# A change to a kernel

A Trainium2 kernel in Tile. Each change is traced through the code before it is run; then its result is given, and at the end why.

## The inputs

From the reference program:

~~~python
D_MODEL = 1024
BATCH = 1
SEQ = 2048
DEPTH = 1
EPS = 1e-6
CONV_WIDTH = 4
MIX_WIDTH = 2 * D_MODEL
ATT_HEAD_DIM = 64
ATT_WIDTH = MIX_WIDTH // 4
ATT_HEADS = ATT_WIDTH // ATT_HEAD_DIM
Q_BLOCK = 128
SSD_HEAD_DIM = 64
SSD_WIDTH = MIX_WIDTH // 2
SSD_HEADS = SSD_WIDTH // SSD_HEAD_DIM
SSD_GROUPS = 2
SSD_STATE = 128
SSD_CHUNK = 128
SSD_CONV_DIM = SSD_WIDTH + 2 * SSD_GROUPS * SSD_STATE
DT_MIN = 0.001
DT_MAX = 0.1
LRU_WIDTH = MIX_WIDTH // 4
LRU_BLOCKS = 8
LRU_BLOCK_DIM = LRU_WIDTH // LRU_BLOCKS
LRU_C = 8.0
IN_SIZES = (ATT_WIDTH, ATT_WIDTH, ATT_WIDTH, ATT_WIDTH, ATT_HEADS,
            SSD_WIDTH, SSD_CONV_DIM, SSD_HEADS,
            LRU_WIDTH, LRU_WIDTH)
D_IN = sum(IN_SIZES)
kernel_name = 'hymba_fox_ssd_rglru_hybrid'
_drawn_inputs = setup_inputs
def setup_inputs(seed: int = 0) -> dict:
    key = jax.random.key(seed)
    ks = jax.random.split(key, 24)
    f32 = jnp.float32
    L = DEPTH
    nrm = lambda k, s: jax.random.normal(k, s, f32)
    x = nrm(ks[0], (BATCH, SEQ, D_MODEL))
    norm_g = 1.0 + 0.05 * nrm(ks[1], (L, D_MODEL))
    w_in = nrm(ks[2], (L, D_MODEL, D_IN)) * D_MODEL ** -0.5
    q_norm_g = 1.0 + 0.05 * nrm(ks[3], (L, ATT_HEAD_DIM))
    k_norm_g = 1.0 + 0.05 * nrm(ks[4], (L, ATT_HEAD_DIM))
    forget_b = jax.random.uniform(ks[5], (L, ATT_HEADS), f32, minval=1.0, maxval=4.0)
    ssd_conv_w = nrm(ks[6], (L, CONV_WIDTH, SSD_CONV_DIM)) * CONV_WIDTH ** -0.5
    ssd_conv_b = 0.02 * nrm(ks[7], (L, SSD_CONV_DIM))
    dt0 = jnp.exp(jax.random.uniform(ks[8], (L, SSD_HEADS), f32) * (math.log(DT_MAX) - math.log(DT_MIN)) + math.log(DT_MIN))
    ssd_dt_bias = dt0 + jnp.log(-jnp.expm1(-dt0))
    ssd_a_log = jnp.log(jax.random.uniform(ks[9], (L, SSD_HEADS), f32, minval=1.0, maxval=16.0))
    ssd_d = 1.0 + 0.1 * nrm(ks[10], (L, SSD_HEADS))
    ssd_norm_g = 1.0 + 0.05 * nrm(ks[11], (L, SSD_WIDTH))
    lru_conv_w = nrm(ks[12], (L, CONV_WIDTH, LRU_WIDTH)) * CONV_WIDTH ** -0.5
    lru_conv_b = 0.02 * nrm(ks[13], (L, LRU_WIDTH))
    lru_w_a = nrm(ks[14], (L, LRU_BLOCKS, LRU_BLOCK_DIM, LRU_BLOCK_DIM)) * LRU_BLOCK_DIM ** -0.5
    lru_b_a = 0.02 * nrm(ks[15], (L, LRU_WIDTH))
    lru_w_x = nrm(ks[16], (L, LRU_BLOCKS, LRU_BLOCK_DIM, LRU_BLOCK_DIM)) * LRU_BLOCK_DIM ** -0.5
    lru_b_x = 0.02 * nrm(ks[17], (L, LRU_WIDTH))
    a_pow_c = jax.random.uniform(ks[18], (L, LRU_WIDTH), f32, minval=0.9, maxval=0.999)
    s = a_pow_c ** (1.0 / LRU_C)
    lru_lambda = jnp.log(s) - jnp.log1p(-s)
    w_out = nrm(ks[19], (L, MIX_WIDTH, D_MODEL)) * MIX_WIDTH ** -0.5
    return {'x': x, 'norm_g': norm_g, 'w_in': w_in, 'q_norm_g': q_norm_g, 'k_norm_g': k_norm_g,
            'forget_b': forget_b, 'ssd_conv_w': ssd_conv_w, 'ssd_conv_b': ssd_conv_b,
            'ssd_dt_bias': ssd_dt_bias, 'ssd_a_log': ssd_a_log, 'ssd_d': ssd_d,
            'ssd_norm_g': ssd_norm_g, 'lru_conv_w': lru_conv_w, 'lru_conv_b': lru_conv_b,
            'lru_w_a': lru_w_a, 'lru_b_a': lru_b_a, 'lru_w_x': lru_w_x, 'lru_b_x': lru_b_x,
            'lru_lambda': lru_lambda, 'w_out': w_out}
def setup_inputs(seed=0):
    import zlib
    import numpy as np
    out = dict(_drawn_inputs(seed))
    spreads = {}
    factors = {'q_norm_g': 8.0, 'k_norm_g': 8.0, 'ssd_conv_b': 3.497, 'lru_b_a': 64.0, 'lru_b_x': 52.417}
    for name, (base, spread) in spreads.items():
        noise = np.random.default_rng([zlib.crc32(name.encode()), seed]).standard_normal(out[name].shape)
        drawn = base * np.exp(spread * noise) if base else spread * noise
        out[name] = jnp.asarray(drawn.astype(out[name].dtype))
    for name, factor in factors.items():
        out[name] = (out[name] * factor).astype(out[name].dtype)
    return out
~~~

## The kernel

This version passes the check below. Parts that the changes do not touch are left out, as marked.

~~~python
from contextlib import ExitStack
import concourse.bass as bass
import concourse.tile as tile
from concourse import mybir
from concourse.masks import make_identity
from concourse._compat import with_exitstack
F32 = mybir.dt.float32
F32R = mybir.dt.float32r
I32 = mybir.dt.int32
BF16 = mybir.dt.bfloat16
AF = mybir.ActivationFunctionType
ALU = mybir.AluOpType
AX = mybir.AxisListType
PSUM = bass.MemoryType.PSUM
DRAM = bass.MemoryType.DRAM
P = 128
S = 2048
D = 1024
NT = S // P
KD = D // P
EPS = 1e-6
# ... lines 22 to 28 stand in the diff
HP = 700
AHEAD = 1
NDV = 3
UP, DOWN = (0, 1, 2, 3, 4, 5, 6, 7), (7, 6, 5, 4, 3, 2, 1, 0)
ORD = (DOWN,) + (UP,) * 6 + (DOWN,)
XB = 8
GM = 1
PB = (2, 3, 2, 1)
@with_exitstack
def hybrid_block(ctx, tc, x, norm_g, w_in, q_norm_g, k_norm_g, forget_b, ssd_conv_w, ssd_conv_b,
                 ssd_dt_bias, ssd_a_log, ssd_d, ssd_norm_g, lru_conv_w, lru_conv_b, lru_w_a,
                 lru_b_a, lru_w_x, lru_b_x, lru_lambda, w_out, out):
    nc = tc.nc
    def tpool(**kw):
        if kw.get("space") is not DRAM:
            kw["reuse_waits"] = "tile"
        return tc.tile_pool(**kw)
    V, A, G, T = nc.vector, nc.scalar, nc.gpsimd, nc.tensor
    dma = nc.sync.dma_start
# ... lines 48 to 51 left out
    cp = ctx.enter_context(tpool(name="const", bufs=1))
    am = ctx.enter_context(tpool(name="am", bufs=4))
# ... lines 54 to 56 left out
    qk_d = {(w, u, p): dram(f"{w}{u}_d{p}", [P, S])
# ... lines 58 to 65 left out
    acs_d = dram("acs_d", [NT, 16, P])
    c_d = dram("c_d", [8, NT, P])
# ... lines 68 to 70 left out
    def ctile(name, shape, dt=F32):
        return cp.tile(shape, dt, name=name, tag=name)
    ident = ctile("ident", [P, P])
    make_identity(nc, ident)
    ones = ctile("ones", [P, P])
    V.memset(ones, 1.0)
    tri = ctile("tri", [P, P])
    G.affine_select(out=tri, in_=ones, pattern=[[1, P]], compare_op=ALU.is_ge, fill=0.0,
                    base=0, channel_multiplier=-1)
    drow = ctile("drow", [P, 16])
    G.dma_start(drow, ssd_d[0:1, :].partition_broadcast(P))
    NV = 102
    cv = ctile("cv", [P, NV])
    ngc = ctile("ngc", [P, 8])
# ... lines 85 to 95 stand in the diff
        i1 = pool.tile([P, n], I32, name=f"{tag}_i", tag="rs_i")
        t = pool.tile([P, n], F32, name=f"{tag}_t", tag="rs_t")
        V.tensor_scalar(i1, v.bitcast(I32), 1, None, op0=ALU.logical_shift_right)
        V.tensor_scalar(y.bitcast(I32), i1, -1.0, float(0x5F3759DF), op0=ALU.mult, op1=ALU.add)
        for _ in range(3):
            V.tensor_tensor(t, y, v, op=ALU.mult)
            V.scalar_tensor_tensor(t, t, -0.5, y, op0=ALU.mult, op1=ALU.mult)
            V.scalar_tensor_tensor(y, t, 1.5, y, op0=ALU.add, op1=ALU.mult)
    def rsqrt1(pool, y, v, scale, tag):
        t = pool.tile([P, 1], F32, name=f"{tag}_t", tag="rs_t1")
        h = pool.tile([P, 1], F32, name=f"{tag}_h", tag="rs_h1")
        A.activation(t, v, AF.Sqrt, scale=scale, bias=eps)
        V.tensor_scalar(h, v, 0.5 * scale, 0.5 * EPS, op0=ALU.mult, op1=ALU.add)
        V.reciprocal(y, t)
        V.scalar_tensor_tensor(t, y, h, y, op0=ALU.mult, op1=ALU.mult)
        V.scalar_tensor_tensor(y, t, -1.5, y, op0=ALU.add, op1=ALU.mult)
    def softplus(pool, y, xin, shape, tag):
        def tmp(nm):
            return pool.tile(shape, F32, name=f"{tag}_{nm}", tag=f"sp_{nm}")
        ax, e, d, z2, p = tmp("a"), tmp("e"), tmp("d"), tmp("z"), tmp("p")
        V.scalar_tensor_tensor(ax, xin, -1.0, xin, op0=ALU.mult, op1=ALU.max)
        A.activation(e, ax, AF.Tanh, scale=1.0 / 16.0)
        V.tensor_scalar(d, e, 1.0, None, op0=ALU.add)
        V.reciprocal(d, d)
        V.tensor_scalar(e, e, -1.0, 1.0, op0=ALU.mult, op1=ALU.add)
        V.tensor_tensor(e, e, d, op=ALU.mult)
        for _ in range(3):
            V.tensor_tensor(e, e, e, op=ALU.mult)
        V.tensor_scalar(d, e, 2.0, None, op0=ALU.add)
        V.reciprocal(d, d)
        V.tensor_tensor(e, e, d, op=ALU.mult)
        V.tensor_tensor(z2, e, e, op=ALU.mult)
        V.tensor_scalar(p, z2, 1.0 / 19.0, None, op0=ALU.mult)
        for k in (17, 15, 13, 11, 9, 7, 5, 3):
            V.scalar_tensor_tensor(p, p, 1.0 / k, z2, op0=ALU.add, op1=ALU.mult)
        V.scalar_tensor_tensor(p, p, 1.0, e, op0=ALU.add, op1=ALU.mult)
        V.tensor_scalar(ax, xin, 0.0, None, op0=ALU.max)
        V.scalar_tensor_tensor(y, p, 2.0, ax, op0=ALU.mult, op1=ALU.add)
    pb = ExitStack()
    up = pb.enter_context(tpool(name="up", bufs=1))
    psY = pb.enter_context(tpool(name="psY", bufs=3, space=PSUM))
    pst = pb.enter_context(tpool(name="pst", bufs=2, space=PSUM))
    psj = pb.enter_context(tpool(name="psj", bufs=3, space=PSUM))
    wrp = pb.enter_context(tpool(name="wrp", bufs=4))
    wp = pb.enter_context(tpool(name="wp", bufs=NSL))
    uh, ul = [], []
    for tb in range(4):
        uh.append([up.tile([P, 512], F32R, name=f"uh{tb}_{k}", tag=f"uh{tb}_{k}")
                   for k in range(KD)])
# ... lines 145 to 151 stand in the diff
        wh, wl = [], []
        for k in range(KD):
            raw = rawp.tile([P, n], F32, name=f"wr{i}_{k}", tag="wr")
            h = wp.tile([P, n], F32R, name=f"wh{i}_{k}", tag="wh")
            l = wp.tile([P, n], F32R, name=f"wl{i}_{k}", tag="wl")
            o = 0
            for c, w in cols:
                dma(raw[:, o:o + w], w_in[k * P:(k + 1) * P, c:c + w])
                o += w
            A.copy(h, raw)
            eng.tensor_tensor(l, raw, h.bitcast(F32), op=ALU.subtract)
            wh.append(h)
            wl.append(l)
        return wh, wl, n
    rtx = ExitStack()
    rtp = rtx.enter_context(tpool(name="rtp", bufs=2, side="right"))
    with tpool(name="p0", bufs=2) as p0, tpool(name="p01", bufs=1) as p01, \
            tpool(name="px", bufs=XB) as px:
        xts = {}
        def load_x(t):
            xts[t] = px.tile([P, D], F32, name=f"xt{t}", tag="xt")
            dma(xts[t], xf[t * P:(t + 1) * P, :])
        ngr = p01.tile([8, P], F32, name="ngr")
        G.dma_start(ngr[0:8, :], norm_g[0].rearrange("(k p) -> k p", p=P))
# ... lines 176 to 199 left out
        for nm, src in (("qg", q_norm_g), ("kg", k_norm_g)):
# ... lines 201 to 207 left out
        def c1(name, i=0):
            j = CV[name] + i
            return cv[:, j:j + 1]
        def norm_x(tb):
            ss = p0.tile([P, 4], F32, name=f"ss{tb}", tag="ss")
            rs = p0.tile([P, 4], F32, name=f"rs{tb}", tag="rs")
            for i in range(4):
                t = tb * 4 + i
                sq = p01.tile([P, D], BF16, name=f"sq{t}", tag="sq")
# ... lines 217 to 232 left out
        for tb in range(4):
            if tb + AHEAD < 4:
                norm_x(tb + AHEAD)
            for k in range(KD):
                pt, tag = ((psY, "Y"), (pst, "pt"))[(tb * KD + k) % 5 % 2]
                pt = pt.tile([P, 512], F32, name=f"pu{tb}_{k}", tag=tag)
# ... lines 239 to 257 left out
    def proj_tok(w, t, name):
        wh, wl, n = w
        ps = psj.tile([P, 512], F32, name=name, tag="pj")
        h, l, sl = uh[t // 4], ul[t // 4], slice(t % 4 * P, t % 4 * P + P)
        for k in range(KD):
            T.matmul(ps[:, 0:n], h[k][:, sl], wh[k], start=(k == 0), stop=False)
            T.matmul(ps[:, 0:n], h[k][:, sl], wl[k], start=False, stop=False)
            T.matmul(ps[:, 0:n], l[k][:, sl], wh[k], start=False, stop=(k == KD - 1))
        return ps
    def proj_tok2(w, t2, name, space=None):
        wh, wl, n = w
        pp, tag = space or (psj, "pj")
        ps = pp.tile([P, 2, 256], F32, name=name, tag=tag)
        for i in range(2):
            t = t2 * 2 + i
            h, l, sl = uh[t // 4], ul[t // 4], slice(t % 4 * P, t % 4 * P + P)
            for k in range(KD):
                T.matmul(ps[:, i, :], h[k][:, sl], wh[k], start=(k == 0), stop=False)
                T.matmul(ps[:, i, :], h[k][:, sl], wl[k], start=False, stop=False)
                T.matmul(ps[:, i, :], l[k][:, sl], wh[k], start=False, stop=(k == KD - 1))
        return ps
    def proj_ch(w, m, tb, name):
        wh, wl, n = w
        ps = psj.tile([P, 512], F32, name=name, tag="pj")
        ms = slice(m * P, m * P + P)
        for k in range(KD):
            T.matmul(ps, wh[k][:, ms], uh[tb][k], start=(k == 0), stop=False)
# ... lines 285 to 297 stand in the diff
                       for i in range(2)]
            else:
                pss = [proj_tok2(w, t2, f"pvz{p}_{t2}")]
            m = 2 // len(pss)
            for j, ps in enumerate(pss):
                ii = slice(j * m, j * m + m)
                pv = ps[:, :, 0:P].rearrange("p i (h d) -> p i h d", d=64)
                A.activation(vs[:, ii, :, 0:64], pv, AF.Copy, scale=0.5)
                V.scalar_tensor_tensor(vs[:, ii, :, 64:128], pv, 0.5,
                                       vs[:, ii, :, 0:64].bitcast(F32), op0=ALU.mult,
                                       op1=ALU.subtract)
                th = (ap1 if p else pool).tile([P, m, P], F32, name=f"th{p}_{t2}_{j}",
                                               tag="sqq")
                A.activation(th, ps[:, :, P:2 * P], AF.Tanh, scale=0.5)
                V.scalar_tensor_tensor(zt[:, ii, :], th, 1.0, ps[:, :, P:2 * P], op0=ALU.add,
                                       op1=ALU.mult)
                if p == 0:
                    V.tensor_copy(etot[:, t2 * 2 + j, 0:8], ps[:, 0, 256:264])
                    V.tensor_copy(dt[:, t2 * 2 + j, :], ps[:, 0, 264:280])
            rr = slice(t2 * 256, t2 * 256 + 256)
            dma(v_d[p][rr].rearrange("(i p) h c -> p i (h c)", p=P),
                vs.bitcast(F32).rearrange("p i h c -> p i (h c)"))
            dma(za_d[p][rr, :].rearrange("(i p) c -> p i c", p=P), zt)
    def conv(pool, ps, prev, wname, bname, m, nm, ntile, acc, tag="", rtp=None):
# ... lines 322 to 327 left out
        A.activation(acc, rt[:, 3:515], AF.Identity, scale=c1(wname, 3 * ntile + m),
                     bias=c1(bname, m))
# ... lines 330 to 334 left out
    g0 = g0x.enter_context(tpool(name="g0", bufs=2))
    with tpool(name="cvp", bufs=2) as pool, tpool(name="cl", bufs=1) as cl:
        for gq in range(6):
# ... lines 338 to 344 left out
            w = weights([(C_X + gq * 256, 256)]) if gq else wx0
            prev = [None, None]
            for tb in range(4):
                for mm in range(2):
                    m = gq * 2 + mm
                    nm = f"x{m}_{tb}"
                    ps = proj_ch(w, mm, tb, f"px{nm}")
                    acc = pool.tile([P, 512], F32, name=f"acc{nm}", tag="acc")
                    prev[mm] = conv(pool, ps, prev[mm], "cw", "cb", m, nm, 12, acc, str(mm), rtp)
                    th = pool.tile([P, 512], F32, name=f"thx{nm}", tag="thx")
                    A.activation(th, acc, AF.Tanh)
                    V.scalar_tensor_tensor(acc, th, 1.0, acc, op0=ALU.add, op1=ALU.mult)
                    ts = slice(tb * 512, tb * 512 + 512)
                    if m >= 8:
                        dma((bt_d if m < 10 else ct_d)[m % 2][:, ts], acc)
                    if m < 10:
                        pt = pst.tile([P, 4, P], F32, name=f"ptx{nm}", tag="pt")
                        for i in range(4):
                            T.transpose(pt[:, i, :], acc[:, i * P:(i + 1) * P], ident)
                        st = pool.tile([P, 4, P], F32, name=f"st{nm}", tag="stx")
                        A.copy(st, pt)
                        if m < 8:
                            dst = xs_d[m // 4][ts, (m % 4) * P:(m % 4 + 1) * P]
                        else:
# ... lines 369 to 374 stand in the diff
        fgb = g1.tile([P, 8], F32, name="fgb")
        G.dma_start(dtb, ssd_dt_bias[0:1, :].partition_broadcast(P))
        G.dma_start(alg, ssd_a_log[0:1, :].partition_broadcast(P))
        G.dma_start(fgb, forget_b[0:1, :].partition_broadcast(P))
        xd = g1.tile([P, NT, 16], F32, name="xd")
        V.tensor_tensor(xd, dt, dtb.unsqueeze(1).broadcast_to([P, NT, 16]),
                        op=ALU.add)
        fx = g1.tile([P, NT, 8], F32, name="fx")
        V.tensor_tensor(fx, etot[:, :, 0:8], fgb.unsqueeze(1).broadcast_to([P, NT, 8]),
                        op=ALU.add)
        softplus(g1, dt.rearrange("p a b -> p (a b)"), xd.rearrange("p a b -> p (a b)"),
                 [P, 256], "spd")
        A.activation(alg, alg, AF.Exp)
        V.tensor_scalar(alg, alg, -1.0, None, op0=ALU.mult)
# ... lines 389 to 398 stand in the diff
        A.activation(etot.rearrange("p a b -> p (a b)"), pa[:, 0:256], AF.Exp)
        V.tensor_tensor(dec.rearrange("p a b -> p (a b)"), pa[:, 0:256], acs2,
                        op=ALU.subtract)
        A.activation(dec, dec, AF.Exp)
        V.tensor_tensor(dec, dec, dt, op=ALU.mult)
        ar = g1.tile([P, 2, P], F32, name="ar")
        for h in range(2):
            pq = psY.tile([P, 512], F32, name=f"par{h}", tag="Y")
            T.transpose(pq[:, 0:P], acs2[:, h * P:(h + 1) * P], ident)
            V.tensor_copy(ar[:, h, :], pq[:, 0:P])
        dma(acs_d.rearrange("(h c) e l -> (c e) h l", h=2), ar)
        fx2 = fx.rearrange("p a b -> p (a b)")
        V.tensor_scalar(fx2, fx2, -1.0, None, op0=ALU.mult)
        lf = g1.tile([P, P], F32, name="lf")
        softplus(g1, lf, fx2, [P, P], "spf")
        V.tensor_scalar(lf, lf, -1.0, None, op0=ALU.mult)
        pc = psY.tile([P, 512], F32, name="pc", tag="Y")
        T.matmul(pc[:, 0:P], tri, lf, start=True, stop=True)
        cc = g1.tile([P, NT, 8], F32, name="cc")
        V.tensor_copy(cc.rearrange("p a b -> p (a b)"), pc[:, 0:P])
        pc = psY.tile([P, 512], F32, name="pc2", tag="Y")
        T.matmul(pc[:, 0:P], ones, lf, start=True, stop=True)
        tt = g1.tile([P, NT, 8], F32, name="tt")
        V.tensor_copy(tt.rearrange("p a b -> p (a b)"), pc[:, 0:P])
        for t in range(1, NT):
            V.tensor_tensor(cc[:, t, :], cc[:, t, :], tt[:, t - 1, :], op=ALU.add)
            if t < NT - 1:
                V.tensor_tensor(tt[:, t, :], tt[:, t, :], tt[:, t - 1, :], op=ALU.add)
        pq = psY.tile([P, 512], F32, name="pct", tag="Y")
        T.transpose(pq[:, 0:P], cc.rearrange("p a b -> p (a b)"), ident)
        cr = g1.tile([P, P], F32, name="cr")
# ... lines 430 to 436 stand in the diff
        HB = 1024
        for m in range(4):
            w = weights([(C_XL + m * P, P), (C_ZL + m * P, P)], eng=G)
            prev = [None]
            for nm, src in (("a", lru_w_a), ("x", lru_w_x)):
                wh = lp1.tile([P, P], F32R, name=f"bdh{nm}{m}", tag=f"bdh{nm}")
                wl = lp1.tile([P, P], F32R, name=f"bdl{nm}{m}", tag=f"bdl{nm}")
                wt = lp1.tile([P, P], F32, name=f"bd{nm}{m}", tag="bd")
                G.memset(wt, 0.0)
                for b in range(2):
                    dma(wt[b * 64:b * 64 + 64, b * 64:b * 64 + 64], src[0, 2 * m + b])
                G.tensor_copy(wh, wt)
                G.tensor_tensor(wl, wt, wh.bitcast(F32), op=ALU.subtract)
                wbd[nm, m] = wh, wl
            XC, RA, MM, ZZ, xp = {}, {}, {}, {}, {}
            hcol = [None]
            def part(tb):
                return tb // 2, slice(tb % 2 * 512, tb % 2 * 512 + 512), f"l{m}_{tb}"
            def stage_x(tb):
                hb, sl, nm = part(tb)
                if tb % 2 == 0:
                    XC[hb] = pool.tile([P, HB], F32, name=f"XC{m}_{hb}", tag="XC")
                ps = proj_ch(w, 0, tb, f"pl{nm}")
                prev[0] = conv(pool, ps, prev[0], "lw", "lb", m, nm, 4, XC[hb][:, sl])
                xh = lxs.tile([P, 512], F32R, name=f"xh{nm}", tag="xh")
                xl = lxs.tile([P, 512], F32R, name=f"xl{nm}", tag="xl")
# ... lines 463 to 465 left out
            def stage_z(tb):
                hb, sl, nm = part(tb)
# ... lines 468 to 479 left out
            def stage_g(tb):
                hb, sl, nm = part(tb)
# ... lines 482 to 484 left out
                xc, ra, mm, zz = XC[hb], RA[hb], MM[hb], ZZ[hb]
                xh, xl = xp.pop(tb)
                def gate(k):
                    wh, wl = wbd[k, m]
                    pg = pst.tile([P, 512], F32, name=f"pg{k}{nm}", tag="pt")
# ... lines 490 to 501 left out
                t2 = pool.tile([P, 512], F32, name=f"tt{nm}", tag="t1")
# ... lines 503 to 511 left out
                V.tensor_tensor(xc, xc, mm, op=ALU.mult)
                V.tensor_tensor_scan(mm, ra, xc, 0.0 if hcol[0] is None else hcol[0],
                                     op0=ALU.mult, op1=ALU.add)
# ... lines 515 to 517 left out
                dma(lr_d[m][:, hb * HB:(hb + 1) * HB], zz)
            for st in LORD.split():
                {"x": stage_x, "z": stage_z, "g": stage_g}[st[0]](int(st[1]))
    with tpool(name="zp", bufs=2, side="right") as pool, tpool(name="g1", bufs=1, side="right") as g1:
        for gq in range(4):
            if gq == GM:
                gates(g1)
            w = weights([(C_ZS + gq * 256, 256)], eng=G if gq < 2 else V)
            for t2 in range(8):
                zt = pool.tile([P, 2, 256], F32, name=f"zs{gq}_{t2}", tag="zs")
                ps = proj_tok2(w, t2, f"pzs{gq}_{t2}", (pst, "pt") if t2 % 5 > 2 and gq == 0 else None)
                th = pool.tile([P, 2, 256], F32, name=f"thzs{gq}_{t2}", tag="thzs")
                A.activation(th, ps, AF.Tanh, scale=0.5)
                V.scalar_tensor_tensor(zt, th, 1.0, ps, op0=ALU.add, op1=ALU.mult)
                dst = zs_d[gq // 2][t2 * 256:(t2 + 1) * 256, (gq % 2) * 256:(gq % 2 + 1) * 256]
                dma(dst.rearrange("(i p) c -> p i c", p=P), zt)
    sx = ExitStack()
# ... lines 535 to 547 stand in the diff
        hs = slice(g * 8, g * 8 + 8)
        xs = s2.tile([P, 8, 64], F32, name=f"xs{u}", tag="xs")
        zz = s1.tile([P, 512], F32, name=f"zz{u}", tag="zz")
        bm = s2.tile([P, P], F32, name=f"bm{u}", tag="bm")
        bt = s2.tile([P, P], F32, name=f"bt{u}", tag="bt")
        ct = s2.tile([P, P], F32, name=f"ct{u}", tag="ct")
        dma(xs.rearrange("p h d -> p (h d)"), xs_d[g][tsl, :])
        dma(zz, zs_d[g][tsl, :])
        dma(bm, b_d[g][tsl, :])
        dma(bt, bt_d[g][:, tsl])
# ... lines 558 to 565 stand in the diff
            xe = s1.tile([P, 8, 64], F32, name=f"xe{u}", tag="xe")
            G.tensor_tensor(xe, xs, dec[:, c, hs].unsqueeze(2).broadcast_to([P, 8, 64]),
                            op=ALU.mult)
        py = psY.tile([P, 512], F32, name=f"py{u}", tag="Y")
        for q in range(2):
            qs = slice(g * 8 + q * 4, g * 8 + q * 4 + 4)
# ... lines 572 to 582 stand in the diff
        y = s2.tile([P, 8, 64], F32, name=f"y{u}", tag="y")
        y2 = y.rearrange("p h d -> p (h d)")
        G.tensor_tensor(xs, xs, drow[:, hs].unsqueeze(2).broadcast_to([P, 8, 64]), op=ALU.mult)
        V.tensor_tensor(y2, py, xs.rearrange("p h d -> p (h d)"), op=ALU.add)
        if state[g] is not None:
            po = psY.tile([P, 512], F32, name=f"po{u}", tag="Y")
            T.matmul(po, ct, state[g].rearrange("p h d -> p (h d)"), start=True, stop=True)
            yo = s1.tile([P, 8, 64], F32, name=f"yo{u}", tag="yo")
            V.tensor_tensor(yo, po.rearrange("p (h d) -> p h d", d=64),
                            eacs[:, c, hs].unsqueeze(2).broadcast_to([P, 8, 64]), op=ALU.mult)
# ... lines 593 to 614 stand in the diff
            else:
                st = state[g]
                G.tensor_tensor(st, st, etot[:, c, hs].unsqueeze(2).broadcast_to([P, 8, 64]),
                                op=ALU.mult)
                V.tensor_tensor(st.rearrange("p h d -> p (h d)"), st.rearrange("p h d -> p (h d)"),
                                pn, op=ALU.add)
            state[g] = st
        def store():
            pt = psY.tile([P, 4, P], F32, name=f"pty{u}", tag="Y")
            for i in range(4):
                T.transpose(pt[:, i, :], y2[:, i * P:(i + 1) * P], ident)
            yt = s1.tile([P, 4, P], F32, name=f"yt{u}", tag="yt")
            A.copy(yt, pt)
            dma(gt_d[g][:, :, tsl].rearrange("i p t -> p i t"), yt)
        return store
    store = None
    for c in range(NT):
        for g in range(2):
            nxt = ssd_unit(c, g)
            if store is not None:
# ... lines 635 to 641 stand in the diff
    heads = {}
    units = [(h, sb) for h in range(8) for sb in ORD[h]]
    def load_head(h):
        p, b = divmod(h, 2)
        hs = slice(b * 64, b * 64 + 64)
        pool = kvB if b else kvA
        kh = pool.tile([P, S], F32R, name=f"kh{h}", tag="kh")
        vv = pool.tile([P, NT, P], F32R, name=f"vv{h}", tag="vv")
        cb = pool.tile([P, S], F32, name=f"cb{h}", tag="cb")
        dma(cb, c_d[h:h + 1].rearrange("h t l -> h (t l)").partition_broadcast(P))
        dma(kh[0:64, :].bitcast(F32), qk_d["k", "h", p][hs, :])
        dma(kh[64:128, :].bitcast(F32), qk_d["k", "l", p][hs, :])
        dma(vv.bitcast(F32), v_d[p][:, b, :].rearrange("(t p) c -> p t c", p=P))
        heads[h] = [kh, vv, cb]
    def load_q(h, sb):
        p, b = divmod(h, 2)
        hs = slice(b * 64, b * 64 + 64)
        qh = kq.tile([P, 512], F32R, name=f"qh{h}_{sb}", tag="qh")
        ql = kq.tile([P, 512], F32R, name=f"ql{h}_{sb}", tag="ql")
        sb -= sb % 2
        qs = slice(sb * 256, sb * 256 + 512)
        for u in range(2):
# ... lines 664 to 701 stand in the diff
    pb.close()
    pcx = ExitStack()
    a4 = cx.enter_context(tpool(name="a4", bufs=4))
    o2 = cx.enter_context(tpool(name="o2", bufs=2))
    a2 = cx.enter_context(tpool(name="a2", bufs=2))
    a3 = cx.enter_context(tpool(name="a3", bufs=3))
    wo = cx.enter_context(tpool(name="wo", bufs=1))
    o1 = cx.enter_context(tpool(name="o1", bufs=1))
    kvB = cx.enter_context(tpool(name="kvB", bufs=1))
    psS = pcx.enter_context(tpool(name="psS", bufs=PB[0], space=PSUM))
    psT = pcx.enter_context(tpool(name="psT", bufs=PB[1], space=PSUM))
    psO = pcx.enter_context(tpool(name="psO", bufs=PB[2], space=PSUM))
    psP = pcx.enter_context(tpool(name="psP", bufs=PB[3], space=PSUM))
    def logits(h, sb):
# ... lines 716 to 718 left out
        def chunk(i, c0):
# ... lines 720 to 724 left out
            if c0 == 0:
                u["L"].append(a4.tile([P, S], F32, name=f"L{h}_{qt}", tag="L"))
# ... lines 727 to 730 left out
            if last:
                cm = a2.tile([P, 512], F32, name=f"cm{h}_{qt}", tag="cm")
                G.affine_select(out=cm[:, 0:w], in_=cc, pattern=[[-1, w]], compare_op=ALU.is_ge,
                                fill=-NEG, base=w - P, channel_multiplier=1)
                cc = cm[:, 0:w]
            qs = slice((sb % 2) * 256 + i * P, (sb % 2) * 256 + i * P + P)
# ... lines 737 to 760 left out
    def attend(h, sb, u, steps, fill):
# ... lines 762 to 767 left out
        po = psO.tile([P, 256], F32, name=f"O{h}_{sb}", tag="O")
# ... lines 769 to 777 left out
        for kp in range(sb + 1):
            pt = psT.tile([P, 2, 256], F32, name=f"T{h}_{sb}_{kp}", tag="T")
# ... lines 780 to 790 left out
            parts = [(slice(0, 2), slice(0, 256))] if not last else [
# ... lines 792 to 812 left out
        G.tensor_tensor(ats, ats, zg, op=ALU.mult)
# ... lines 814 to 816 left out
    def load_wo(ks):
        w = {}
        for j, k in enumerate(ks):
# ... lines 820 to 825 left out
            for n in range(2):
                cs = slice(n * 512, n * 512 + 512)
# ... lines 828 to 843 left out
    def sweep(w, psP, psX, parts, resid, dst, ts):
        ks = [k0 + i for _, k0 in parts for i in range(4)]
        def mix(t):
            tsl = slice(t * P, (t + 1) * P)
            mh = o2.tile([P, 8, P], F32R, name=f"mh{t}_{ks[0]}", tag="mh")
            ml = o2.tile([P, 8, P], F32R, name=f"ml{t}_{ks[0]}", tag="ml")
            for j, (kind, k0) in enumerate(parts):
                sl = slice(j * 4, j * 4 + 4)
                mt = o1.tile([P, 4, P], F32, name=f"mt{t}_{k0}", tag=f"mt{j}")
                if kind == "att":
                    dma(mt.rearrange("p i c -> p (i c)"), at_d[tsl, :])
                    src = psX.tile([P, 4, P], F32, name=f"px{t}_{k0}", tag="X")
                    for i in range(4):
                        T.transpose(src[:, i, :], mt[:, i, :], ident)
                    A.copy(mh[:, sl, :], src)
                    V.tensor_tensor(ml[:, sl, :], src, mh[:, sl, :].bitcast(F32), op=ALU.subtract)
                    continue
                if kind == "lru":
                    for m in range(4):
                        dma(mt[:, m, :], lr_d[m][:, tsl])
                else:
                    dma(mt, gt_d[kind][:, :, tsl].rearrange("i p t -> p i t"))
                A.copy(mh[:, sl, :], mt)
                G.tensor_tensor(ml[:, sl, :], mt, mh[:, sl, :].bitcast(F32), op=ALU.subtract)
            return mh, ml
        cur = mix(ts[0])
        for i, t in enumerate(ts):
# ... lines 871 to 889 stand in the diff
        for st in steps:
            st()
    w = load_wo(range(8, 16))
    filler = sweep(w, psP, None, ((1, 8), ("lru", 12)), xf, pt_d, range(NT))
    count = [0, 0]
    recent = []
# ... lines 896 to 904 stand in the diff
        nxt, steps = logits(*units[i + 1]) if i + 1 < len(units) else (None, [])
        attend(h, sb, cur, steps, fill)
        cur = nxt
    for _ in filler:
        pass
    pcx.close()
    psP2 = cx.enter_context(tpool(name="psP2", bufs=5, space=PSUM))
    psX = cx.enter_context(tpool(name="psX", bufs=3, space=PSUM))
    w = load_wo(list(range(4, 8)) + list(range(0, 4)))
    for _ in sweep(w, psP2, psX, ((0, 4), ("att", 0)), pt_d, of, range(NT - 1, -1, -1)):
        pass
    cx.close()
# ... lines 917 to 920 left out
def kernel(**inputs):
# ... lines 922 to 928 left out
    for name in _INS:
        a = _np.ascontiguousarray(inputs[name])
        arrays[f"in_{name}_dram"] = a
        args.append(nc.dram_tensor(f"in_{name}_dram", a.shape, _mybir.dt.from_np(a.dtype), kind="ExternalInput").ap())
    for i, (shape, dtype) in enumerate(_OUTS):
        dt = _mybir.dt.from_np(_np.dtype(dtype))
        args.append(nc.dram_tensor(f"out_{i}_dram", shape, dt, kind="ExternalOutput").ap())
# ... lines 936 to 940 left out
~~~

## The check

Each version is built for the chip and then run in the instruction-level simulator with its race detector on. The run must end, and the outputs must be finite and agree with the reference within bounds. A version can fail by a data race, a semaphore race, a deadlock, NaN or inf, wrong values, a read of memory that it has not written, or a refusal by the build. The simulator fills memory that was never written with NaN and refuses most reads of bytes that still belong to an earlier tile. Tile gives a tile its slot at its first write; tiles of one tag take their slots in the order in which the code first writes them, while other ready work may be reordered; a deadlock over slots is found when the kernel is built.

## Change 1, to the kernel above

~~~diff
--- before.py
+++ after.py
@@ -22,7 +22,9 @@
 C_Q, C_K, C_V, C_ZA, C_F, C_ZS, C_X, C_DT, C_XL, C_ZL = (
     0, 512, 1024, 1536, 2048, 2056, 3080, 4616, 4632, 5144)
 NEG = -1.0e30
-NSL = 11
+NSL = 10
+NQ = 4
+QB = 5
 ZPOOL = True
 LORD = "x0 x1 z0 g0 x2 z1 g1 x3 z2 z3 g2 g3"
 LAG = 4
@@ -85,11 +87,7 @@
     eps = ctile("eps", [P, 1])
     V.memset(eps, EPS)
     CV = {}
-    dt = ctile("dt", [P, NT, 16])
-    acs = ctile("acs", [P, NT, 16])
-    eacs = ctile("eacs", [P, NT, 16])
-    dec = ctile("dec", [P, NT, 16])
-    etot = ctile("etot", [P, NT, 16])
+    rsn = ctile("rsn", [P, NT, 2])
     lsp = ctile("lsp", [P, 4])
     nlsp = ctile("nlsp", [P, 4])
     def rsqrt(pool, y, v, n, tag):
@@ -145,7 +143,7 @@
         ul.append([up.tile([P, 512], F32R, name=f"ul{tb}_{k}", tag=f"ul{tb}_{k}")
                    for k in range(KD)])
     gcount = [0]
-    def weights(cols, rawp=wrp, eng=V):
+    def weights(cols, rawp=wrp, eng=V, wp=wp):
         n = sum(w for _, w in cols)
         i = gcount[0]
         gcount[0] += 1
@@ -285,13 +283,13 @@
             T.matmul(ps, wh[k][:, ms], ul[tb][k], start=False, stop=False)
             T.matmul(ps, wl[k][:, ms], uh[tb][k], start=False, stop=(k == KD - 1))
         return ps
-    def group_vz(pool, p):
+    def group_vz(pool, vpool, p):
         cols = [(C_V + p * P, P), (C_ZA + p * P, P)]
         if p == 0:
             cols += [(C_F, 8), (C_DT, 16)]
-        w = weights(cols)
+        w = weights(cols, *((gwr, V, gw) if p == 0 else ()))
         for t2 in range(8):
-            vs = pool.tile([P, 2, 2, P], F32R, name=f"vs{p}_{t2}", tag="qk")
+            vs = vpool.tile([P, 2, 2, P], F32R, name=f"vs{p}_{t2}", tag="qk")
             zt = pool.tile([P, 2, P], F32, name=f"zt{p}_{t2}", tag="zt")
             if p == 0:
                 pss = [proj_tok(w, t2 * 2 + i, f"pvz{p}_{t2 * 2 + i}")[:, 0:280].unsqueeze(1)
@@ -369,6 +367,10 @@
                             dst = b_d[m - 8][ts, :]
                         dma(dst.rearrange("(i p) c -> p i c", p=P), st)
     rtx.close()
+    sgx = ExitStack()
+    sg = sgx.enter_context(tpool(name="sg", bufs=1, side="right"))
+    dt, nacs, eacs, dec, etot = (sg.tile([P, NT, 16], F32, name=nm)
+                                 for nm in ("dt", "nacs", "eacs", "dec", "etot"))
     def gates(g1):
         dtb = g1.tile([P, 16], F32, name="dtb")
         alg = g1.tile([P, 16], F32, name="alg")
@@ -389,10 +391,12 @@
         adt2 = g1.tile([P, 256], F32, name="adt")
         adt = adt2.rearrange("p (a b) -> p a b", b=16)
         V.tensor_tensor(adt, dt, alg.unsqueeze(1).broadcast_to([P, NT, 16]), op=ALU.mult)
-        acs2 = acs.rearrange("p a b -> p (a b)")
+        acs2 = g1.tile([P, 256], F32, name="acs")
         pa = psY.tile([P, 512], F32, name="pacs", tag="Y")
         T.matmul(pa[:, 0:256], tri, adt2, start=True, stop=True)
         V.tensor_copy(acs2, pa[:, 0:256])
+        V.tensor_scalar(nacs.rearrange("p a b -> p (a b)"), pa[:, 0:256], -1.0, None,
+                        op0=ALU.mult)
         pa = psY.tile([P, 512], F32, name="ptot", tag="Y")
         T.matmul(pa[:, 0:256], ones, adt2, start=True, stop=True)
         A.activation(eacs.rearrange("p a b -> p (a b)"), acs2, AF.Exp)
@@ -430,7 +434,8 @@
         V.tensor_copy(cr, pq[:, 0:P])
         for t in range(NT):
             dma(c_d[:, t, :], cr[t * 8:(t + 1) * 8, :])
-    group_vz(g0, 0)
+    with tpool(name="gwr", bufs=4) as gwr, tpool(name="gw", bufs=8) as gw:
+        group_vz(g0, g0, 0)
     g0x.close()
     with tpool(name="lxs", bufs=2) as lxs, tpool(name="lp1", bufs=1) as lp1, tpool(name="lp", bufs=2) as pool:
         wbd = {}
@@ -535,13 +540,6 @@
     s1 = sx.enter_context(tpool(name="s1", bufs=1, side="right"))
     s2 = sx.enter_context(tpool(name="s2", bufs=2, side="right"))
     state = [None, None]
-    def split(src, h, l):
-        A.copy(h, src)
-        G.tensor_tensor(l, src, h.bitcast(F32), op=ALU.subtract)
-    def mm3(ps, st, mv):
-        T.matmul(ps, st[0], mv[0], start=True, stop=False)
-        T.matmul(ps, st[0], mv[1], start=False, stop=False)
-        T.matmul(ps, st[1], mv[0], start=False, stop=True)
     def ssd_unit(c, g):
         u = f"{c}_{g}"
         tsl = slice(c * P, (c + 1) * P)
@@ -558,8 +556,6 @@
         dma(ct, ct_d[g][:, tsl])
         pc = psY.tile([P, 512], F32, name=f"cb{u}", tag="Y")
         T.matmul(pc[:, 0:P], bt, ct, start=True, stop=True)
-        cbm = s1.tile([P, P], F32, name=f"cbm{u}", tag="cbm")
-        V.tensor_tensor(cbm, pc[:, 0:P], tri, op=ALU.mult)
         xd = s1.tile([P, 8, 64], F32, name=f"xd{u}", tag="xd")
         G.tensor_tensor(xd, xs, dt[:, c, hs].unsqueeze(2).broadcast_to([P, 8, 64]), op=ALU.mult)
         if c < NT - 1:
@@ -572,11 +568,13 @@
             ab = s2.tile([P, 4, P], F32, name=f"ab{u}_{q}", tag="ab")
             dma(ab.rearrange("p h l -> p (h l)"),
                 acs_d[c:c + 1, qs, :].rearrange("c h l -> c (h l)").partition_broadcast(P))
-            G.tensor_tensor(ab, ab, acs[:, c, qs].unsqueeze(2).broadcast_to([P, 4, P]),
-                            op=ALU.subtract)
-            V.tensor_scalar(ab, ab, 0.0, None, op0=ALU.min)
-            A.activation(ab, ab, AF.Exp)
-            G.tensor_tensor(ab, ab, cbm.unsqueeze(1).broadcast_to([P, 4, P]), op=ALU.mult)
+            G.affine_select(out=ab, in_=ab, pattern=[[0, 4], [1, P]], compare_op=ALU.is_ge,
+                            fill=NEG, base=0, channel_multiplier=-1)
+            for e in range(4):
+                i = g * 8 + q * 4 + e
+                A.activation(ab[:, e, :], ab[:, e, :], AF.Exp, bias=nacs[:, c, i:i + 1])
+            V.tensor_tensor(ab, ab, pc[:, 0:P].unsqueeze(1).broadcast_to([P, 4, P]),
+                            op=ALU.mult)
             for e in range(4):
                 o = (q * 4 + e) * 64
                 T.matmul(py[:, o:o + 64], ab[:, e, :], xd[:, q * 4 + e, :], start=True, stop=True)
@@ -593,22 +591,10 @@
             V.tensor_tensor(y, y, yo, op=ALU.add)
         V.tensor_tensor(y2, y2, zz, op=ALU.mult)
         sq = s1.tile([P, 512], F32, name=f"sqy{u}", tag="yo")
-        ss = s2.tile([P, 1], F32, name=f"ss{u}", tag="ss")
-        rs = s2.tile([P, 1], F32, name=f"rs{u}", tag="rs")
-        A.activation(sq, y2, AF.Square, accum_out=ss)
-        V.tensor_scalar(ss, ss, 1.0 / 512.0, 4.0 * EPS, op0=ALU.mult, op1=ALU.add)
-        rsqrt(s2, rs, ss, 1, f"rg{u}")
-        A.activation(y2, y2, AF.Copy, scale=rs)
+        A.activation(sq, y2, AF.Square, accum_out=rsn[:, c, g:g + 1])
         if c < NT - 1:
             pn = psY.tile([P, 512], F32, name=f"pn{u}", tag="Y")
-            bh = s1.tile([P, P], F32R, name=f"bh{u}", tag="cbm")
-            bl = s2.tile([P, P], F32R, name=f"bl{u}", tag="bt")
-            split(bm, bh, bl)
-            xh = s1.tile([P, 512], F32R, name=f"xeh{u}", tag="xeh")
-            x2 = xe.rearrange("p h d -> p (h d)")
-            xl = s1.tile([P, 512], F32R, name=f"xel{u}", tag="xd")
-            split(x2, xh, xl)
-            mm3(pn, (bh, bl), (xh, xl))
+            T.matmul(pn, bm, xe.rearrange("p h d -> p (h d)"), start=True, stop=True)
             if state[g] is None:
                 st = s1.tile([P, 8, 64], F32, name=f"st{u}", tag=f"st{g}")
                 V.tensor_copy(st.rearrange("p h d -> p (h d)"), pn)
@@ -635,7 +621,13 @@
                 store()
             store = nxt
     store()
+    rs2 = rsn.rearrange("p a b -> p (a b)")
+    V.tensor_scalar(rs2, rs2, 1.0 / 512.0, 4.0 * EPS, op0=ALU.mult, op1=ALU.add)
+    rsv = s1.tile([P, NT * 2], F32, name="rsv")
+    V.tensor_copy(rsv, rs2)
+    rsqrt(s2, rs2, rsv, NT * 2, "rg")
     sx.close()
+    sgx.close()
     cx = ExitStack()
     kvA = cx.enter_context(tpool(name="kvA", bufs=1, side="right"))
     kq = cx.enter_context(tpool(name="kq", bufs=2, side="right"))
@@ -664,38 +656,48 @@
             dma(qh[u * 64:u * 64 + 64, :].bitcast(F32), qk_d["q", "h", p][hs, qs])
             dma(ql[u * 64:u * 64 + 64, :].bitcast(F32), qk_d["q", "l", p][hs, qs])
         heads[h][3:] = [qh, ql]
-    with tpool(name="ap", bufs=2) as pool, tpool(name="ap1", bufs=1) as ap1:
+    with tpool(name="ap", bufs=2) as pool, tpool(name="ap1", bufs=1) as ap1, \
+            tpool(name="qkp", bufs=QB) as qkp:
         for p in range(4):
             w = weights([(C_Q + p * P, P), (C_K + p * P, P)])
-            for t2 in range(8):
-                qk = pool.tile([P, 2, 256], F32, name=f"qk{p}_{t2}", tag="qk")
-                ss = pool.tile([P, 8], F32, name=f"sqk{p}_{t2}", tag="sqk")
-                rs = pool.tile([P, 8], F32, name=f"rqk{p}_{t2}", tag="rqk")
-                ps = proj_tok2(w, t2, f"pqk{p}_{t2}")
-                A.copy(qk, ps)
-                sq = ap1.tile([P, 2, 256], F32, name=f"sq{p}_{t2}", tag="sqq")
-                A.activation(sq, ps, AF.Square)
-                V.tensor_reduce(ss, sq.rearrange("p i (h d) -> p (i h) d", d=64), axis=AX.X,
-                                op=ALU.add)
-                V.tensor_scalar(ss, ss, 1.0 / 64.0, EPS, op0=ALU.mult, op1=ALU.add)
-                rsqrt(ap1, rs, ss, 8, f"rk{p}{t2}")
-                qv = qk.rearrange("p i (h d) -> p (i h) d", d=64)
-                V.tensor_tensor(qv, qv, rs.unsqueeze(2).broadcast_to([P, 8, 64]), op=ALU.mult)
-                pt = pst.tile([P, 2, 256], F32, name=f"ptq{p}_{t2}", tag="pt")
-                for j in range(2):
-                    for i in range(2):
-                        T.transpose(pt[:, j, i * P:(i + 1) * P], qk[:, i, j * P:(j + 1) * P], ident)
-                ts = slice(t2 * 256, (t2 + 1) * 256)
-                for j, (wn, gn) in enumerate((("q", "qg"), ("k", "kg"))):
-                    sh = pool.tile([P, 256], F32R, name=f"sth{p}_{t2}_{j}", tag="sth")
-                    sl = pool.tile([P, 256], F32R, name=f"stl{p}_{t2}_{j}", tag="stl")
-                    A.activation(sh, pt[:, j, :], AF.Copy, scale=c1(gn))
-                    V.scalar_tensor_tensor(sl, pt[:, j, :], c1(gn), sh.bitcast(F32), op0=ALU.mult,
-                                           op1=ALU.subtract)
-                    dma(qk_d[wn, "h", p][:, ts], sh.bitcast(F32))
-                    dma(qk_d[wn, "l", p][:, ts], sl.bitcast(F32))
+            for th in range(8 // NQ):
+                ss = pool.tile([P, NQ, 8], F32, name=f"sqk{p}_{th}", tag="sqk")
+                rs = pool.tile([P, NQ, 8], F32, name=f"rqk{p}_{th}", tag="rqk")
+                qks = []
+                for i in range(NQ):
+                    t2 = th * NQ + i
+                    qk = qkp.tile([P, 2, 256], F32, name=f"qk{p}_{t2}", tag="qk")
+                    qks.append(qk)
+                    ps = proj_tok2(w, t2, f"pqk{p}_{t2}")
+                    A.copy(qk, ps)
+                    sq = ap1.tile([P, 2, 256], F32, name=f"sq{p}_{t2}", tag="sqq")
+                    A.activation(sq, ps, AF.Square)
+                    V.tensor_reduce(ss[:, i, :], sq.rearrange("p i (h d) -> p (i h) d", d=64),
+                                    axis=AX.X, op=ALU.add)
+                s2_, r2_ = (z.rearrange("p a b -> p (a b)") for z in (ss, rs))
+                V.tensor_scalar(s2_, s2_, 1.0 / 64.0, EPS, op0=ALU.mult, op1=ALU.add)
+                rsqrt(ap1, r2_, s2_, NQ * 8, f"rk{p}{th}")
+                for i, qk in enumerate(qks):
+                    t2 = th * NQ + i
+                    qv = qk.rearrange("p i (h d) -> p (i h) d", d=64)
+                    V.tensor_tensor(qv, qv, rs[:, i, :].unsqueeze(2).broadcast_to([P, 8, 64]),
+                                    op=ALU.mult)
+                    pt = pst.tile([P, 2, 256], F32, name=f"ptq{p}_{t2}", tag="pt")
+                    for j in range(2):
+                        for i2 in range(2):
+                            T.transpose(pt[:, j, i2 * P:(i2 + 1) * P],
+                                        qk[:, i2, j * P:(j + 1) * P], ident)
+                    ts = slice(t2 * 256, (t2 + 1) * 256)
+                    for j, (wn, gn) in enumerate((("q", "qg"), ("k", "kg"))):
+                        sh = pool.tile([P, 256], F32R, name=f"sth{p}_{t2}_{j}", tag="sth")
+                        sl = pool.tile([P, 256], F32R, name=f"stl{p}_{t2}_{j}", tag="stl")
+                        A.activation(sh, pt[:, j, :], AF.Copy, scale=c1(gn))
+                        V.scalar_tensor_tensor(sl, pt[:, j, :], c1(gn), sh.bitcast(F32),
+                                               op0=ALU.mult, op1=ALU.subtract)
+                        dma(qk_d[wn, "h", p][:, ts], sh.bitcast(F32))
+                        dma(qk_d[wn, "l", p][:, ts], sl.bitcast(F32))
             if p > 0:
-                group_vz(pool, p)
+                group_vz(pool, qkp, p)
             if p == 2:
                 load_head(0)
                 load_q(*units[0])
@@ -871,19 +873,31 @@
             nxt = mix(ts[i + 1]) if i + 1 < NT else None
             tsl = slice(t * P, (t + 1) * P)
             mh, ml = cur
-            for n in range(2):
-                cs = slice(n * 512, n * 512 + 512)
-                xr = o2.tile([P, 512], F32, name=f"xr{t}_{n}_{ks[0]}", tag="xr")
-                dma(xr, resid[tsl, cs])
-                ps = psP.tile([P, 512], F32, name=f"po{t}_{n}_{ks[0]}", tag="P")
+            for n in range(4):
+                cs = slice(n * 256, n * 256 + 256)
+                if n % 2 == 0:
+                    xr = o2.tile([P, 512], F32, name=f"xr{t}_{n}_{ks[0]}", tag="xr")
+                    dma(xr, resid[tsl, n * 256:n * 256 + 512])
+                xc = xr[:, n % 2 * 256:n % 2 * 256 + 256]
+                ps = psP.tile([P, 2, 256], F32, name=f"po{t}_{n}_{ks[0]}", tag="P")
                 for j, k in enumerate(ks):
                     yield
                     h, l = w[k]
-                    T.matmul(ps, mh[:, j, :], h[:, cs], start=(j == 0), stop=False)
-                    T.matmul(ps, mh[:, j, :], l[:, cs], start=False, stop=False)
-                    T.matmul(ps, ml[:, j, :], h[:, cs], start=False, stop=(j == 7))
-                V.tensor_tensor(xr, xr, ps, op=ALU.add)
-                dma(dst[tsl, cs], xr)
+                    o = ps[:, j // 4, :]
+                    T.matmul(o, mh[:, j, :], h[:, cs], start=(j == 0), stop=False,
+                             skip_group_check=True)
+                    T.matmul(o, mh[:, j, :], l[:, cs], start=False, stop=False,
+                             skip_group_check=True)
+                    T.matmul(o, ml[:, j, :], h[:, cs], start=False, stop=(j % 4 == 3),
+                             skip_group_check=True)
+                for j, (kind, _) in enumerate(parts):
+                    if kind in (0, 1):
+                        V.scalar_tensor_tensor(xc, ps[:, j, :], rsn[:, t, kind:kind + 1], xc,
+                                               op0=ALU.mult, op1=ALU.add)
+                    else:
+                        V.tensor_tensor(xc, xc, ps[:, j, :], op=ALU.add)
+                if n % 2:
+                    dma(dst[tsl, n * 256 - 256:n * 256 + 256], xr)
             cur = nxt
     with tc.high_priority(offset=HP):
         cur, steps = logits(*units[0])
@@ -896,9 +910,9 @@
     def fill(ins):
         count[0] += 1
         recent.append(ins)
-        want = count[0] * 256 // 288
-        if want > count[1]:
-            count[1] = want
+        want = count[0] * 512 // 288
+        while want > count[1]:
+            count[1] += 1
             with tc.issue_after(recent[max(0, len(recent) - 1 - LAG)].ins):
                 next(filler, None)
     for i, (h, sb) in enumerate(units):
~~~

### Trace

1. The hunks in order.
- Constants: `NSL` 11 to 10 (pool `wp`), new `NQ = 4`, `QB = 5`.
- Const pool: `dt, acs, eacs, dec, etot` leave, `rsn` [P,16,2] enters.
- `weights` takes `wp` as an argument.
- `group_vz`: p=0 uses `gwr`, `gw`; `vs` comes from `vpool`, tag "qk".
- New right-side pool `sg` holds `dt, nacs, eacs, dec, etot`.
- `gates`: `acs2` moves to `g1`; `nacs` is minus the cumulative sum.
- Pools `gwr` (4) and `gw` (8) wrap `group_vz(g0, g0, 0)`.
- `split`, `mm3` and `cbm` are removed.
- Decay mask: `affine_select`, Exp with bias `nacs`, product with PSUM `pc` (tag "Y").
- SSD norm: sum of squares into `rsn`; `pn` is one fp32 matmul.
- `rsqrt` on `rsn` after the loop; `sgx.close()`.
- q/k loop batched by 4, pool `qkp` (5).
- `sweep`: four 256-column trips, two groups per `psP` bank, scale by `rsn`.
- `fill`: 512 yields, `while` loop.

2. Weight slots. `weights` writes 8 "wh" and 8 "wl" tiles per call, and each projection reads all 8. `wp` with 10 slots and `gw` with 8 hold one call. For p=0 the extra arguments `(gwr, V, gw)` bind to `rawp, eng, wp`, the order of the signature. The n = 280 call was what sized the "wh"/"wl" tags. It now lives in `gw`, so `wp` falls from 11×2×1120 = 24640 B to 10×2×1024 = 20480 B per partition. `gw` plus `gwr` take 17920 + 4480 = 22400 B during `group_vz(…, 0)` only, beside `up` (131072 B) and small pools. `qkp` takes 10240 B against 4096 B before, while the const pool sheds 5120 B. The full total cannot be formed, because several tiles are left out.

3. Pool `sg`. The five tiles carry distinct names, and their tags are not given. Do they share the one slot of `bufs=1`? The default tag follows the tile's name, here passed as `name=nm`. `g1`, also `bufs=1`, holds `dtb, alg, fgb, xd` live together by `name=` alone, which needs separate tags. The difference is that `sg.tile` sits in a generator with no single assigned variable; the explicit name gives five slots. Nesting on the right side: `rtx.close()`, then `sg` opens, `zp`/`g1` open and close, `s1`/`s2` open, `sx.close()`, `sgx.close()`. That is last in, first out. Writers: `group_vz` p=0 writes `dt` and `etot[:, :, 0:8]`, and `gates` (at gq=1) writes the rest before `ssd_unit` reads them.

4. `nacs`. `V.tensor_scalar(nacs…, pa[:, 0:256], -1.0, …)` has one PSUM input on VectorE, next to the copy from the same bank on the same engine. It is written under the first `pa`, before `pa` is rebound to "ptot". The layout (c,e) matches `nacs[:, c, i:i+1]`; for c=15, g=1, q=1, e=3, i = 15, in range. `acs2` is read only inside `gates`.

5. The mask. `ab[p, h, l]` holds acs at time l, and p is the source time. The select value is `0*h + l - p`, kept where it is ≥ 0, the same rule as `tri`. Elsewhere it is `NEG`. Then exp(ab + nacs[p]) is exp(acs_l − acs_p) ≤ 1 on kept entries, and exp(−1e30 + finite) is 0. The mask precedes Exp, so no positive argument overflows. `pc[p, l]` = B_p·C_l is finite, so 0 × pc is 0, which equals the old `tri` product. GpSimd touches only SBUF here, and the PSUM read is on VectorE with one PSUM input. The Trainium skill, page "PSUM — Partial Sum Buffer", allows VectorE one PSUM tensor input.

6. Slots of tag "Y" (3). The write order in a unit is `pc`, `py`, `po`, `pn`, then the previous unit's `pty`. `pc` now lives until the q=1 product, while `py` is first written in q=0: two live. The q=1 product needs `ab` (2 slots) and nothing from `po`. `po` takes the third slot, and `pn` takes the slot of `pc`, `py` or `po` once released. `pty` reads the earlier `y` (tag "y", 2 slots: the earlier and the current). No cycle forms.

7. `rsn`. The unit (c,g) writes `rsn[:, c, g]` by `accum_out`, for all 32 columns. Whether `accum_out` overwrites is settled by the old use on a fresh `ss` tile, where an add onto NaN fill would have failed. After the loop `rs2` is scaled by 1/512 plus 4·EPS, copied to `rsv`, and `rsqrt(s2, rs2, rsv, 32)` writes y = `rs2` from v = `rsv`. The copy keeps v apart from y. `y2` is stored unnormalised, and the scale is per token, so it commutes with the output projection. Any gain by `ssd_norm_g` is in left-out lines and is per channel. `pn` = `bm`ᵀ·`xe` has N = 512 fp32, one bank, the same form as `po`.

8. The q/k loop. For th=0, t2 = 0..3 hold four "qk" tiles until `rs` exists; 4 ≤ 5 slots. Each `ps` is freed by `A.copy` and Square, and `sq` (one slot) by the reduce. `ss[:, i, :]` for i = 0..3 fills all 32 columns before `s2_` is read. At th=1, t2 = 4 takes the fifth slot and t2 = 5 waits for the transposes of t2 = 0, which come earlier in program order. `vs` [P,2,2,128] is 2048 B like `qk`, and is written after the loop. The last trip, t2 = 7, has ts = 1792:2048.

9. Two groups in one bank. `ps` [P,2,256] fp32 is 2 KiB. Group 0 (j = 0..3) writes columns 0:256 and group 1 (j = 4..7) writes 256:512. Does j=4 with `start=False` add onto stale data? `start=(j == 0)` fires once, and by the same PSUM page it clears the bits of the whole bank on the written quadrants, here all 128 partitions. Columns 256:512 are therefore clear at j=4, so its first matmul overwrites and later ones add. The page names this idiom as valid for disjoint columns, and matmuls complete in program order. The simulator follows these bits. `skip_group_check=True` is a new argument; the Trainium skill does not say whether it is accepted.

10. Scale and residual. `parts[j]` covers `mh[:, 4j:4j+4]`, which is `ps[:, j, :]`. Sweep one: kind 1 uses `rsn[:, t, 1]`, and "lru" adds plainly. Sweep two: kind 0 uses `rsn[:, t, 0]`, with ks = 4..7 then 0..3. The partitions of `ps` are the tokens of tile t, as in `rsn[:, c, g]`. `"lru" in (0, 1)` is false. n=0 loads columns 0:512, and n=1 uses `xr[:, 256:512]` and stores 0:512. n=2 loads 512:1024, and n=3 stores `3*256-256` = 512 to 1024. The readers depend on the writers of the tile, and Tile serialises same-bank access across engines.

11. `fill`. Yields total 16×4×8 = 512. With 8 heads × (1+…+8) = 288 calls, `want` ends at 512, and the closing `for _ in filler` drains any remainder. `psP` has one slot: for that slot the next `ps` waits on the VectorE adds, whose inputs besides `ps`, `xr` and `rsn`, do not depend on attention. PSUM sizes are unchanged at 2+3+2+1 banks.

12. No step reached a certain fault. The riskiest new access is the j=4 matmul without `start`, closed by `start=(j == 0)` on the shared bank. Remaining doubts are build-side: SBUF space at `gw`/`qkp`, the tags of `sg`, and the new argument. The forecast is a pass.

Verdict before the run: it passes the check (chance of passing: 66 in 100).

### Result

The version passed the check.

## Why change 1 passed

A near version produced NaN or inf:

~~~text
NonfiniteError: dt.float32@ab0_0_1_7530_set+256:[[512, 128], [1, 128]]_acted has 370 nonfinite elements, 2.25830078125%
~~~

From that version to this one:

~~~diff
--- before.py
+++ after.py
@@ -557,6 +557,4 @@
         pc = psY.tile([P, 512], F32, name=f"cb{u}", tag="Y")
         T.matmul(pc[:, 0:P], bt, ct, start=True, stop=True)
-        cbm = s1.tile([P, P], F32, name=f"cbm{u}", tag="cbm")
-        V.tensor_tensor(cbm, pc[:, 0:P], tri, op=ALU.mult)
         xd = s1.tile([P, 8, 64], F32, name=f"xd{u}", tag="xd")
         G.tensor_tensor(xd, xs, dt[:, c, hs].unsqueeze(2).broadcast_to([P, 8, 64]), op=ALU.mult)
@@ -571,9 +569,11 @@
             dma(ab.rearrange("p h l -> p (h l)"),
                 acs_d[c:c + 1, qs, :].rearrange("c h l -> c (h l)").partition_broadcast(P))
+            G.affine_select(out=ab, in_=ab, pattern=[[0, 4], [1, P]], compare_op=ALU.is_ge,
+                            fill=NEG, base=0, channel_multiplier=-1)
             for e in range(4):
                 i = g * 8 + q * 4 + e
                 A.activation(ab[:, e, :], ab[:, e, :], AF.Exp, bias=nacs[:, c, i:i + 1])
-            V.scalar_tensor_tensor(ab, ab, 1.0, cbm.unsqueeze(1).broadcast_to([P, 4, P]),
-                                   op0=ALU.min, op1=ALU.mult)
+            V.tensor_tensor(ab, ab, pc[:, 0:P].unsqueeze(1).broadcast_to([P, 4, P]),
+                            op=ALU.mult)
             for e in range(4):
                 o = (q * 4 + e) * 64
~~~

The weakest place is the argument of Exp in `ssd_unit`. With `bias=nacs[:, c, i:i + 1]` the activation computes exp(acs_l − acs_p). `acs` is a running sum of `dt` times the negated `alg`, so it falls with time. For l < p the argument is positive, and fp32 exp overflows above about 88. The kernel before the change clamped first: `V.tensor_scalar(ab, ab, 0.0, None, op0=ALU.min)`. This version keeps it right with `G.affine_select(… fill=NEG …)` ahead of Exp, which sets the entries with l < p to −1e30.

The near version lacked that line and applied `op0=ALU.min` only after Exp. The message names `ab0_0_1` at offset 256, that is c=0, g=0, q=1, e = 256/128 = 2, head 6. It counts 370 of 128×128 = 16384 elements, 2.258%, likely those with p far above l. The deciding rule comes from the message: an activation output must be finite, whatever a later instruction does to it. On the chip, min(inf, 1.0) times `cbm` might have given 0 (not run).

The other risk is two groups in one `psP` bank. `start=(j == 0)` fires once per bank, and the groups use disjoint columns. The Trainium skill, page "PSUM — Partial Sum Buffer", gives this idiom as valid.

The trace in hindsight. Step 5 decided it: "The mask precedes Exp, so no positive argument overflows" closes the fault that the near version hit. Step 12 ranked the j=4 matmul as riskiest and did not name this place. Step 3 guessed that tags follow `name=`. Step 2 could not form the SBUF total. Step 7 left `ssd_norm_g` to left-out lines. Step 11 took 288 calls from the constant and 8×36, since the calls of `fill` are not printed. The result settles, for the build and the simulator, the space at `gw` and `qkp`, five separate slots in `sg`, and acceptance of `skip_group_check=True`. Chip behaviour of Exp at −1e30 is not run.

To carry over. When a subtraction is folded into the `bias` of an Exp over a causal decay matrix, check that a mask or clamp still acts on the argument before the activation. A clamp placed after Exp leaves inf in the activation's output, and the simulator stops on it.
